# A change to a kernel

A Trainium2 kernel in raw Bass. Each change is traced through the code before it is run; then its result is given, and at the end why.

## The inputs

From the reference program:

~~~python
D_MODEL = 1024
BATCH = 1
SEQ = 1024
DEPTH = 1
HEAD_DIM = 64
ATTN_HEADS = 8
ATTN_KV_HEADS = 2
ATTN_GROUP = ATTN_HEADS // ATTN_KV_HEADS
RET_HEADS = 8
ATTN_WIDTH = ATTN_HEADS * HEAD_DIM
KV_WIDTH = ATTN_KV_HEADS * HEAD_DIM
RET_WIDTH = RET_HEADS * HEAD_DIM
MIX_WIDTH = ATTN_WIDTH + RET_WIDTH
IN_PROJ = ATTN_WIDTH + 2 * KV_WIDTH + 4 * RET_WIDTH
WINDOW = 128
BLOCK = 128
RET_CHUNK = 128
ROPE_THETA = 10000.0
D_FF = -(-8 * D_MODEL // (3 * 256)) * 256
EPS = 1e-6
NEG_INF = -1e30
DIL_GROUPS = ((128, 1), (512, 4), (2048, 16))
N_GROUPS = 3
HEADS_PER_GROUP = 4
N_ATTN_HEADS = N_GROUPS * HEADS_PER_GROUP
ATTN_W = N_ATTN_HEADS * HEAD_DIM
ATTN_OUT_W = HEADS_PER_GROUP * HEAD_DIM
BLK = 128
SGU_CHUNK = 128
SGU_GROUPS = 4
SGU_W = 512
SGU_GROUP_W = SGU_W // SGU_GROUPS
N_BRANCH = 2
IN_W = 3 * ATTN_W + 2 * SGU_W + N_BRANCH * D_MODEL
MEM_LEN = 256
MEM_HEADS = 4
MEM_HEAD_DIM = 128
MEM_W = MEM_HEADS * MEM_HEAD_DIM
D_FF_2 = -(-8 * D_MODEL // (3 * 256)) * 256
def setup_inputs(seed=0):
    out = dict(first_inputs(seed))
    for name, value in second_inputs(seed + 1).items():
        if name != "x":
            out[name + "_2"] = value
    return out
def setup_inputs(seed=0):
    import zlib
    import numpy as np
    out = dict(_drawn_inputs(seed))
    spreads = {}
    factors = {'q_norm_w': 8.0,
     'k_norm_w': 8.0,
     'attn_sink': 8.0,
     'ret_norm_w': 6.138,
     'ffn_norm_w': 3.774,
     'g_mix_2': 6.577,
     'b_gate_2': 4.126,
     'g_sgu_2': 8.0,
     'g_cross_2': 8.0,
     'g_mem_2': 8.0,
     'g_ffn_2': 13.162}
    for name, (base, spread) in spreads.items():
        noise = np.random.default_rng([zlib.crc32(name.encode()), seed]).standard_normal(out[name].shape)
        drawn = base * np.exp(spread * noise) if base else spread * noise
        out[name] = __import__('jax').numpy.asarray(drawn.astype(out[name].dtype))
    for name, factor in factors.items():
        out[name] = (out[name] * factor).astype(out[name].dtype)
    return out
~~~

## The kernel

This version passes the check below. Parts that the changes do not touch are left out, as marked.

~~~python
from contextlib import ExitStack
import numpy as np
import concourse.bass as bass
from concourse import mybir
F32 = mybir.dt.float32
F32R = mybir.dt.float32r
ACT = mybir.ActivationFunctionType
ALU = mybir.AluOpType
AX = mybir.AxisListType
P = 128
S = 1024
D = 1024
KT = D // P
# ... lines 14 to 20 left out
U_Q1, U_K1, U_V1, U_RK, U_RV, U_RQ, U_RG = 0, 4, 5, 6, 10, 14, 18
# ... lines 22 to 45 left out
def ffn_tables():
    done, slot, freed, piece = {}, {}, [], {}
    n = 0
    for kind, b in SEQ:
# ... lines 50 to 72 left out
DONE, SLOT, FREED, PIECE, N_DONE = ffn_tables()
# ... lines 74 to 78 left out
V_N1, V_F1, V_GMIX, V_GCROSS, V_GMEM, V_GFFN, V_GFIN = (8 * i for i in range(7))
V_BGATE = 56
V_QN, V_KN = 72, 73
# ... lines 82 to 128 left out
class Count:
    def __init__(self, sem, n=0):
        self.sem, self.n, self.reg, self.per = sem, n, None, 0
# ... lines 132 to 142 left out
    uses, seen = [], [0] * 6
# ... lines 144 to 154 left out
def program(nc, xT, memT, ws, vec, cst, rope, bias, wsp, bsg, outT):
    ctx = ExitStack()
    uses = stage_bank_uses()
    def sem(name):
        return ctx.enter_context(nc.semaphore(name))
    with ctx:
        def sb(stack, name, shape, dt=F32):
            return stack.enter_context(nc.sbuf_tensor(name, shape, dt))
        with ExitStack() as st:
            XH = sb(st, "XH", [P, KT, S], F32R)
            XL = sb(st, "XL", [P, KT, S], F32R)
        with ExitStack() as st:
            CST2 = sb(st, "CST2", [P, NCONST - C_DIF1])
            DT = sb(st, "DT", [P, 2, 4, P])
# ... lines 169 to 174 stand in the diff
            KZ = sb(st, "KZ", [P, 2, 8, 64])
            QX = sb(st, "QX", [P, 2, 2, 4, P])
            SI = sb(st, "SI", [P, 2, 2, 4, P])
        sb(ctx, "moving_place", [P, 2 * KT * S])
        WRAW = sb(ctx, "WRAW", [P, 2, 1024])
# ... lines 180 to 185 stand in the diff
        XX = sb(ctx, "XX", [P, 2048])
        STAT = sb(ctx, "STAT", [P, 96])
        with ExitStack() as st:
            RK = sb(st, "RK", [P, 4, S])
            RV = sb(st, "RV", [P, NB, 512])
            RQ = sb(st, "RQ", [P, 4, S])
            RG = sb(st, "RG", [P, 4, S])
# ... lines 193 to 195 left out
            ROPE = sb(st, "ROPE", [P, 2, S])
# ... lines 197 to 200 left out
        with ExitStack() as st:
            H = sb(st, "H", [P, KT, S])
# ... lines 203 to 244 left out
        PS = ctx.enter_context(nc.psum_tensor("PS", [P, 8, HALF], F32))
        SB, OB, MB = 4, 6, 7
        IDENT, BD, ONES = (CST[:, c:c + P] for c in (C_ID, C_BD, C_ONE))
        def v(col, n=1):
            return VEC[:, col:col + n]
        def half(h):
            return slice(h * HALF, (h + 1) * HALF)
# ... lines 252 to 254 left out
        vec_in, x_in, rope_in, mask_in, cst2_in, xr_in = map(sem, ("vec_in", "x_in", "rope_in", "mask_in", "cst2_in", "xr_in"))
        x_in2, bias_in0, bias_in1, sgu_in, mem_in = map(sem, ("x_in2", "bias_in0", "bias_in1", "sgu_in", "mem_in"))
        h_out, y_out = map(sem, ("h_out", "y_out"))
        x_part = [sem(f"x_part{q}") for q in range(4)]
        raw_in = [sem("raw_in0"), sem("raw_in1")]
        hi_split, unit_split = map(sem, ("hi_split", "unit_split"))
        full = [sem(f"bank{b}_full") for b in range(6)]
        free = [sem(f"bank{b}_free") for b in range(6)]
        scaled, x_high, x_split = map(sem, ("scaled", "x_high", "x_split"))
        squared, summed = map(sem, ("squared", "summed"))
        col_sum, root, inv_root, spread = map(sem, ("col_sum", "root", "inv_root", "spread"))
        m_full, m_free = map(sem, ("m_full", "m_free"))
        sq_ready, proj_done, rot_read = map(sem, ("sq_ready", "proj_done", "rot_read"))
        scores, masked, negmax, exped, probs = map(sem, ("scores", "masked", "negmax", "exped", "probs"))
        turned, pt_ready, pv_done, o_out = map(sem, ("turned", "pt_ready", "pv_done", "o_out"))
        act_step, dve_step = map(sem, ("act_step", "dve_step"))
        vec_ready = sem("vec_ready")
        r_tab_d, r_tab_a = map(sem, ("r_tab_d", "r_tab_a"))
# ... lines 273 to 279 stand in the diff
        p1_copied, u2_made, c11_made, v_made, c22_made, w_made, c21_made, c12_made = map(sem, (
            "p1_copied", "u2_made", "c11_made", "v_made", "c22_made", "w_made", "c21_made", "c12_made"))
        th_made, gate_mul, hid_made, hid_high, hid_low, h_added = map(sem, (
            "th_made", "gate_mul", "hid_made", "hid_high", "hid_low", "h_added"))
        diffs, rescaled = map(sem, ("diffs", "rescaled"))
        gelu_sq, gelu_arg, gelu_th, v_root, v_ready, w_masked = map(sem, (
            "gelu_sq", "gelu_arg", "gelu_th", "v_root", "v_ready", "w_masked"))
        ya_val, ya_high, ya_split, ys_val, ys_high, ys_split, mix_read, merged = map(sem, (
            "ya_val", "ya_high", "ya_split", "ys_val", "ys_high", "ys_split", "mix_read", "merged"))
        h_back = [sem(f"h_back{i}") for i in range(4)]
        mem_sq, mem_sum, mem_root, mem_inv, mem_spread, mem_val, mem_high, mem_split = map(sem, (
            "mem_sq", "mem_sum", "mem_root", "mem_inv", "mem_spread", "mem_val", "mem_high", "mem_split"))
        vm_turned, vm_copied, final = map(sem, ("vm_turned", "vm_copied", "final"))
        block = ctx.enter_context(nc.Block())
        XS_N1, XS_Y1, XS_F1, XS_GMIX, XS_MG, XS_CR, XS_YC, XS_F2 = 0, 16, 32, 48, 64, 80, 96, 104
        def slots(u0, u1):
            return ([(u0, 0), (u0 + 1, 0), (u0, 1), (u0 + 1, 1)]
                    + [(u, h) for u in range(u0 + 2, u1) for h in range(2)])
        SLOTS1 = slots(0, U_WO1)
        KIND1 = "qqqqkv" + "rrrr" + "vvvv" + "RRRR" + "gggg"
        def window(b):
            k0 = max(b - 1, 0)
# ... lines 302 to 307 stand in the diff
            return t[:, 4 * (q % 2):4 * (q % 2) + 4, half(q // 2)]
        def x_squares(q):
            return (XX[:] if q % 2 == 0 else ROOM[:]).rearrange("p (k t) -> p k t", k=4)
        def r_squares(n):
            return (ACC[:, 0], ACC[:, 1], SQ[:, 0], SQ[:, 1])[n % 4]
# ... lines 313 to 316 left out
        def unit_done(eng, u):
            eng.wait_ge(full[2 * (u % 2) + 1], u // 2 + 1)
# ... lines 319 to 404 left out
        def _(sp):
# ... lines 406 to 418 left out
            def ffn(f, u0):
                for r in range(N_PIECE):
                    kind, b, q = PIECE_OF[r]
                    if r < 4:
                        sp.wait_ge(unit_split, 2 * (u0 - 1 + r // 2))
# ... lines 424 to 447 left out
        def _(pool):
            def split_unit(i, j, wait_used):
                pool.wait_ge(raw_in[j], 16 * i + 16)
                if wait_used:
                    pool.wait_ge(full[2 * j + 1], i)
# ... lines 453 to 457 left out
            pool.wait_ge(vec_in, 32)
# ... lines 459 to 464 left out
            pool.wait_ge(proj_done, 26)
# ... lines 466 to 489 left out
            def fast(f, b):
# ... lines 491 to 497 left out
                pool.tensor_tensor(S1, a21, a22, ALU.add).then_inc(w_sum, 1)
# ... lines 499 to 514 left out
            def ffn(f, u0):
# ... lines 516 to 526 left out
                for n in range(8):
                    pool.wait_ge(squared, base + n + 1)
                    pool.wait_ge(summed, base + n)
                    pool.tensor_tensor(ACC[:, 0], ACC[:, 0], SQ[:, n % 2], ALU.add).then_inc(summed, 1)
# ... lines 531 to 545 left out
        def _(pe):
            nm = Count(m_full)
            def products(bank, j, kts, rh, rl, wcol=0, cols=HALF, hook=None, split=None):
# ... lines 549 to 558 left out
                last.then_inc(full[bank], 1)
            def unit_half(u, h, hook=None):
# ... lines 561 to 563 left out
                products(bank, j, range(KT), lambda kt: XH[:, kt, half(h)], lambda kt: XL[:, kt, half(h)], hook=hook,
                         split=None if h else 2 * u + 2)
            def first_units(u0, xs, k=None, between=None):
                for h in range(2):
                    for u in (u0, u0 + 1):
# ... lines 569 to 583 stand in the diff
                            if h == 0 and kt in (0, 4):
                                pe.wait_ge(unit_split, 2 * u + 1 + kt // 4)
                            pe.wait_ge(x_high, xs + 8 * h + kt + 1)
                            pe.matmul(PS[:, bank], WH[:, j, w], XH[:, kt, half(h)], start=(kt == 0), stop=False)
                            pe.matmul(PS[:, bank], WL[:, j, w], XH[:, kt, half(h)], start=False, stop=False)
                            pe.wait_ge(x_split, xs + 8 * h + kt + 1)
                            last = pe.matmul(PS[:, bank], WH[:, j, w], XL[:, kt, half(h)], start=False, stop=(kt == KT - 1))
                            if kt == KT - 1:
                                last.then_inc(full[bank], 1)
            def norm_sums(k, h):
                pe.wait_ge(summed, 2 * h + 2 if not k else 16 * k + 4 if h else 16 * k - 4 if k in (2, 5) else 16 * k + 3)
                for b in range(4 * h, 4 * h + 4):
                    last = pe.matmul(PS[:, MB, b:b + 1], ACC[:, b // 4, blk(b % 4)], ONES[:, 0:1], start=True, stop=True)
                last.then_inc(col_sum, 1)
            def norm_spread(k, h):
                pe.wait_ge(inv_root, 2 * k + h + 1)
                for b in range(4 * h, 4 * h + 4):
                    last = pe.matmul(PS[:, OB + h, blk(b % 4)], STAT[:, 8 + b:9 + b].to_broadcast((P, P)), IDENT,
                                     start=True, stop=True)
                last.then_inc(spread, 1)
            def last_unit(u, k, kts=range(KT), rh=None, rl=None):
                j = u % 2
                for h in range(2):
                    def hook(kt):
                        if h == 1 and kt == kts[len(kts) // 2]:
                            norm_sums(k, 0)
                    bank = 2 * j + h
                    pe.wait_ge(free[bank], uses[u][bank])
                    products(bank, j, kts, rh[h] if rh else (lambda kt: XH[:, kt, half(h)]),
                             rl[h] if rl else (lambda kt: XL[:, kt, half(h)]), hook=hook, split=None if h else 2 * u + 2)
# ... lines 614 to 622 stand in the diff
                if s == 0:
                    pe.wait_ge(proj_done, 10)
                if s == 1:
                    pe.wait_ge(masked, 1)
# ... lines 627 to 643 left out
            def values1(s):
# ... lines 645 to 650 left out
                for kt in range(nk):
                    for hh in range(2):
                        last = pe.matmul(PS[64 * hh:64 * hh + 64, OB, 0:P], V1[:, k0 + kt, 64 * hh:64 * hh + 64],
                                         PT1[:, kt, blk(hh)], start=(kt == 0), stop=(kt == nk - 1))
                last.then_inc(pv_done, 1)
            def after1(g):
                u, h = SLOTS1[g]
# ... lines 658 to 666 stand in the diff
                    pe.wait_ge(free[bank], uses[u][bank] + 1)
                    pe.wait_ge(m_free, nm.n)
                    for b in range(4):
# ... lines 670 to 676 stand in the diff
                s = g - 12
                if s >= 0:
                    scores1(s)
                def hook(kt):
# ... lines 681 to 687 stand in the diff
                if s >= 1:
                    values1(s - 1)
            turn1(31)
            values1(31)
            def r_turn(t):
                c = r_chunk(t)
                if t == 0:
# ... lines 695 to 698 left out
                    pe.wait_ge(proj_done, 26)
# ... lines 700 to 769 left out
            for c in range(NB):
# ... lines 771 to 775 left out
                r_outs(c)
                if c == 4:
                    r_sums(0)
# ... lines 779 to 788 stand in the diff
                first_units(u0, xs, between=between)
                with pe.Fori(1, 3) as i:
                    for j in range(2):
                        loop_unit(u0, i, j)
                for h in range(2):
                    unit_half(u0 + 6, h)
                last_unit(u0 + 7, k)
            def loop_unit(u0, i, j, kts=range(KT), rh=None, rl=None, hwait=None):
                for h in range(2):
                    bank = 2 * j + h
                    pe.wait_ge(free[bank], i + uses[u0][bank])
                    products(bank, j, kts, rh[h] if rh else (lambda kt: XH[:, kt, half(h)]),
                             rl[h] if rl else (lambda kt: XL[:, kt, half(h)]),
                             hook=hwait(h) if hwait else None,
                             split=None if h else 4 * i + 2 * (u0 + j + 1) if len(kts) > 4 else 4 * i + 2 * (u0 + j) + 1)
            def ffn(f, u0, xs, k):
# ... lines 805 to 810 left out
                def plain(b):
                    first = 4 * b
                    if b == 0:
                        for bank in range(4):
                            pe.wait_ge(free[bank], uses[u0][bank])
                    else:
                        pe.wait_ge(x_split, xs + 16)
                        pe.wait_ge(free[4], uses[u0][4])
                        pe.wait_ge(free[5], uses[u0][5])
                    for h in range(2):
                        for kt in range(KT):
# ... lines 822 to 824 left out
                            for m in range(2):
# ... lines 826 to 834 left out
                                if b == 0:
                                    pe.wait_ge(x_split, xs + 8 * h + kt + 1)
# ... lines 837 to 932 left out
            def through_mb(k, n):
# ... lines 934 to 948 left out
                if item[0] == "v":
                    u = U_G[item[1]] + 4 + item[2]
                    src = [ACC[:, item[3], blk(c)] for c in range(4)]
# ... lines 952 to 954 left out
                else:
# ... lines 956 to 958 left out
                    src = [ACC[:, h, blk(c)] for c in range(4)]
# ... lines 960 to 1097 left out
            def cross_out(n, second, h):
# ... lines 1099 to 1103 left out
                if n == 0:
                    pe.wait_ge(x_split, XS_YC + 4 * h + 4)
# ... lines 1106 to 1128 left out
        def _(act):
# ... lines 1130 to 1135 left out
            def norm_root(k, h):
                if h == 0:
                    load_sqrt()
                act.wait_ge(col_sum, 2 * k + h + 1)
                act.activation(STAT[:, 4 * h:4 * h + 4], PS[:, MB, 4 * h:4 * h + 4], ACT.Sqrt, scale=1.0 / D,
                               bias=v(V_EPS)).then_inc(root, 1)
            def high(dst, src, scale=1.0):
                act.activation(dst, src, ACT.Copy, scale=scale).then_inc(x_high, 1)
                nx.n += 1
            def norm_high(k, first=0, last=16):
                for n in range(first, last):
                    if n == 2 and k != 3:
                        norm_root(k, 1)
                    act.wait_ge(scaled, nsc.n + 1)
                    nsc.n += 1
                    high(XH[:, n % 8, half(n // 8)], XX[:, (n % 2) * HALF:(n % 2 + 1) * HALF])
            def square(t, h, bank, use):
                act.wait_ge(free[bank], use + 1)
                act.wait_ge(summed, nsq.n - 1)
                act.activation(SQ[:, nsq.n % 2], H[:, t, half(h)], ACT.Square).then_inc(squared, 1)
                nsq.n += 1
            def last_squares(u, k):
                for t in (6, 7):
                    for h in range(2):
                        bank = 2 * ((u + t) % 2) + h
                        square(t, h, bank, uses[u + t][bank])
                        if (t, h) == (7, 0):
                            norm_root(k, 0)
            act.dma_start(VEC[:], vec).then_inc(vec_in, 16)
            act.dma_start(CST[:], cst[:, 0:NKEEP]).then_inc(vec_in, 16)
# ... lines 1166 to 1219 stand in the diff
                if kind in "qk":
# ... lines 1221 to 1227 stand in the diff
                    nm.n += 1
                    src = PS[:, MB].rearrange("p (a b) -> p a b", a=4)
                    if u == U_V1:
                        dst = V1[:, 4 * h:4 * h + 4, :]
                    else:
                        dst = RV[:, 4 * h:4 * h + 4, blk(u - U_RV)]
                    act.activation(dst, src, ACT.Copy).then_inc(m_free, 1)
# ... lines 1235 to 1243 left out
            def copy_turned1(s):
                nk = window(s // 4)[1]
                act.wait_ge(turned, s + 1)
                if s >= 1:
                    act.wait_ge(pv_done, s)
# ... lines 1249 to 1264 stand in the diff
            act.wait_ge(x_split, 16)
            act.activation(GC[:, 0], v(V_LF, 4), ACT.Exp, scale=float(P))
            act.activation(GC[:, 1], v(V_LB, 4), ACT.Exp, scale=float(P))
            act.activation(ZT[:, 0], v(V_LFB, 8), ACT.Exp, scale=v(V_ZF))
            act.activation(ZT[:, 1], v(V_LBB, 8), ACT.Exp, scale=v(V_ZB)).then_inc(r_tab_a, 1)
            act.wait_ge(cst2_in, 16)
            for d in range(2):
                for j in range(4):
                    c = (C_XF, C_XB)[d] - C_DIF1
                    last = act.activation(XI[:, d, j], CST2[:, c:c + P], ACT.Exp, scale=v((V_LF, V_LB)[d] + j))
# ... lines 1275 to 1277 left out
            def r_copy(c):
                act.wait_ge(r_out, c + 1)
                act.activation(RQ[0:64, :, blk(c)], PS[0:64, OB].rearrange("p (a b) -> p a b", a=4), ACT.Copy)
                act.activation(RQ[64:128, :, blk(c)], PS[64:128, OB + 1].rearrange("p (a b) -> p a b", a=4),
                               ACT.Copy).then_inc(r_copied, 1)
            def r_square(h):
                if h:
                    act.wait_ge(r_sum, 1)
                else:
                    act.wait_ge(r_copied, 4)
                    act.wait_ge(m_full, nm.n)
# ... lines 1289 to 1292 left out
            def r_roots(h):
                act.wait_ge(r_sum, h + 1)
                act.activation(r_stat(h), PS[:, 3 + h, 0:32], ACT.Sqrt, scale=1.0 / 64, bias=v(V_EPS)).then_inc(r_root, 1)
# ... lines 1296 to 1302 left out
            for n in range(16):
                kt, h = n % 8, n // 8
                if n == 4:
                    r_square(1)
                    act.dma_start(H[:, 0:4], xT[:, 0:4]).then_inc(x_in, 16)
                    act.dma_start(H[:, 4:8], xT[:, 4:8]).then_inc(x_in2, 16)
# ... lines 1309 to 1313 left out
            def residual(u0, k):
                if k is None:
                    return
                with act.Fori(0, 3) as i:
                    nsq.loop(i, 4)
                    for j in range(2):
                        for h in range(2):
                            bank = 2 * j + h
                            act.wait_ge(free[bank], i + (uses[u0][bank] + 1))
                            act.wait_ge(summed, nsq.at(1))
                            act.activation(SQ[:, h], H[:, 2 * i + j, half(h)], ACT.Square).then_inc(squared, 1)
# ... lines 1325 to 1327 left out
            def vm_copy(n):
                act.wait_ge(vm_turned, n + 1)
                act.activation(VM[:, :, blk(n)], PS[:, 4, 0:2 * P].rearrange("p (a b) -> p a b", a=2),
                               ACT.Copy).then_inc(vm_copied, 1)
            def ffn(f, k):
                hid, bases = 44 * f, N_DONE * f
                def high_part(s):
# ... lines 1335 to 1343 left out
                    act.activation(WHS[:, s % 4], weight(s), ACT.Copy).then_inc(w_high, 1)
# ... lines 1345 to 1348 left out
                def tanh(b, h, src):
                    if b:
                        act.wait_ge(hid_low, hid + 2 * (b - 1) + h + 1)
                    act.activation(TH2[:, h], src, ACT.Tanh, scale=0.5).then_inc(th_made, 1)
                def hidden_high(b, h):
                    act.wait_ge(hid_made, hid + 2 * b + h + 1)
                    act.activation(HH[:, b % 2, half(h)], TH2[:, h], ACT.Copy).then_inc(hid_high, 1)
                def t_highs(kt):
                    base = 16 * f + 4 * kt
                    act.wait_ge(t_made, base + 1)
                    act.activation(XH[:, kt, half(1)], XX[:, 0:HALF], ACT.Copy).then_inc(t_high, 1)
                    act.wait_ge(t_made, base + 4)
                    for n, at in ((1, 2), (2, 0), (3, 4)):
                        act.activation(TR[:, kt, at], XX[:, HALF * n:HALF * (n + 1)], ACT.Copy).then_inc(t_high, 1)
# ... lines 1363 to 1388 left out
                for kind, b in SEQ[2:]:
                    if kind == "fast":
                        at, first = FAST * f + b - 2, 4 * (b % 2)
                        for name in GROUPS:
                            done = DONE[kind, b, name]
                            high_parts(done)
                            act.wait_ge(prod, bases + done)
                            if name == "P1":
                                act.wait_ge(gate_mul, hid + 2 * b - 1)
                                act.activation(P1C, PS[:, first], ACT.Copy).then_inc(p1_copied, 1)
# ... lines 1399 to 1409 left out
                    for o in range(16):
                        high_parts(DONE[kind, b, o])
                        if b == DOWNS - 1:
                            act.wait_ge(h_added, 16 * DOWNS * f + 16 * b + o + 1)
                            act.wait_ge(summed, nsq.n - 1)
                            t, h = down_tile(b, o)
                            act.activation(SQ[:, nsq.n % 2], H[:, t, half(h)], ACT.Square).then_inc(squared, 1)
# ... lines 1417 to 1434 left out
            def evacuate2(k):
# ... lines 1436 to 1440 left out
                if kind in "qkv":
# ... lines 1442 to 1449 left out
                    src = d.rearrange("p (j r) -> p j r", r=(1, 4, 16)[g])
                    act.activation(by_residue(dst, h, g), src, ACT.Copy,
                                   scale=0.125 if kind == "q" else 1.0).then_inc(free[bank], 1)
# ... lines 1453 to 1483 left out
            def copy_mb(k, n):
# ... lines 1485 to 1489 left out
                src = PS[:, MB].rearrange("p (a b) -> p a b", a=4)
# ... lines 1491 to 1497 left out
            for k in range(57):
                done = [k - 1] if k else []
# ... lines 1500 to 1544 left out
            for i in range(1, 8):
                for n in range(2):
                    u = U_GATE + 3 * i + n
                    for h in range(2):
                        bank = 2 * (u % 2) + h
                        act.wait_ge(full[bank], uses[u][bank] + 1)
# ... lines 1551 to 1554 left out
            for n in range(16):
# ... lines 1556 to 1559 left out
                if n == 7:
                    unit_done(act, U_GATE + 23)
                    for q in range(4):
                        act.dma_start(H[:, 2 * q:2 * q + 2], H_DRAM[:, 2 * q:2 * q + 2]).then_inc(h_back[q], 16)
                    act.dma_start(MT[:], memT).then_inc(mem_in, 16)
                high(XH[:, n % 8, half(n // 8)], mg(n % 8)[:, half(n // 8)], scale=0.5)
            def memory_key(n):
                u = MEM_UNITS[n]
                bank = 2 * (u % 2) + 1
                act.wait_ge(full[bank], uses[u][bank] + 1)
                act.activation(KM[:, n], PS[:, bank, 0:MEM], ACT.Copy).then_inc(free[bank], 1)
            act.wait_ge(mem_in, 16)
            act.activation(XX[:], MT[:].rearrange("p a b -> p (a b)"), ACT.Square).then_inc(mem_sq, 1)
            for t in range(8):
# ... lines 1574 to 1579 left out
                if t == 1:
                    act.wait_ge(mem_sum, 1)
                    act.activation(STAT[:, 40:42], PS[:, MB, 0:2], ACT.Sqrt, scale=1.0 / D, bias=v(V_EPS)).then_inc(mem_root, 1)
                if t == 3:
                    act.wait_ge(mem_val, 1)
                    act.activation(MH[:].rearrange("p a b -> p (a b)"), XX[:], ACT.Copy).then_inc(mem_high, 1)
# ... lines 1586 to 1588 left out
            for n in range(3, 8):
# ... lines 1590 to 1593 left out
                else:
                    act.wait_ge(full[bank], uses[u][bank] + 1)
                    if n == 4:
                        act.wait_ge(col_sum, 8)
                    if n >= 6:
                        act.wait_ge(vm_turned, n - 5)
                    act.activation(ACC[:, u % 2, 0:MEM], PS[:, bank, 0:MEM], ACT.Copy).then_inc(free[bank], 1)
# ... lines 1601 to 1605 left out
            for n in range(4):
                for h in range(2):
                    u = U_CQ + n
                    bank = 2 * (u % 2) + h
                    act.wait_ge(full[bank], uses[u][bank] + 1)
                    act.activation(CQ[:, n, half(h)], PS[:, bank], ACT.Copy, scale=128 ** -0.5).then_inc(free[bank], 1)
# ... lines 1612 to 1616 left out
            for c in range(18):
# ... lines 1618 to 1625 left out
                if c >= 2:
# ... lines 1627 to 1630 left out
                    act.activation(pt3(a), PS[:, 4 + a % 2].rearrange("p (a b) -> p a b", a=2),
                                   ACT.Copy).then_inc(pt_ready, 1)
# ... lines 1633 to 1645 left out
            for q in range(4):
                h, kts = q // 2, slice(4 * (q % 2), 4 * (q % 2) + 4)
                act.wait_ge(final, 4 * q + 4)
                act.dma_start(outT[:, kts, half(h)], H[:, kts, half(h)]).then_inc(y_out, 16)
            act.wait_ge(y_out, 64)
        @block.vector
        def _(dve):
# ... lines 1653 to 1660 left out
            def add_squares():
                h = nsm.n % 2
                dve.wait_ge(squared, nsm.at() + 1)
                dve.tensor_tensor(ACC[:, h], ACC[:, h], SQ[:, h], ALU.add).then_inc(summed, 1)
# ... lines 1665 to 1667 left out
            def low(dst, src, hi, scale=None):
                dve.wait_ge(x_high, nx.n + 1)
                nx.n += 1
                if scale is None:
                    ins = dve.tensor_tensor(dst, src, hi.bitcast(F32), ALU.subtract)
                else:
                    ins = dve.scalar_tensor_tensor(out=dst, in0=src, scalar=scale, in1=hi.bitcast(F32),
                                                   op0=ALU.mult, op1=ALU.subtract)
                ins.then_inc(x_split, 1)
            def norm_inverse(k, h):
                dve.wait_ge(root, 2 * k + h + 1)
                dve.reciprocal(STAT[:, 8 + 4 * h:12 + 4 * h], STAT[:, 4 * h:4 * h + 4]).then_inc(inv_root, 1)
            def norm_scale(k, gain):
                for n in range(17):
                    if n < 16:
                        kt, h = n % 8, n // 8
                        if n == 2:
                            norm_inverse(k, 1)
                        if kt == 0:
                            dve.wait_ge(spread, 2 * k + h + 1)
                        if nx.n:
                            dve.wait_ge(x_split, nx.n)
                        dve.scalar_tensor_tensor(out=XX[:, (n % 2) * HALF:(n % 2 + 1) * HALF], in0=H[:, kt, half(h)],
                                                 scalar=v(gain + kt), in1=PS[:, OB + h], op0=ALU.mult,
                                                 op1=ALU.mult).then_inc(scaled, 1)
                        nsc.n += 1
                    if n:
                        m = n - 1
                        if n == 16:
                            dve.wait_ge(scaled, nsc.n)
                        low(XL[:, m % 8, half(m // 8)], XX[:, (m % 2) * HALF:(m % 2 + 1) * HALF],
                            XH[:, m % 8, half(m // 8)])
            dve.wait_ge(vec_in, 32)
            lf = VEC[:, V_LF:V_LF + 8]
            lfb = VEC[:, V_LFB:V_LFB + 16]
            dve.scalar_tensor_tensor(out=lf, in0=lf, scalar=-1.0, in1=lf, op0=ALU.mult, op1=ALU.min)
# ... lines 1704 to 1725 stand in the diff
                kind = KIND1[u]
                a, r = ACC[:, g % 2], SQ[:, g % 2]
                if kind == "v":
# ... lines 1729 to 1739 stand in the diff
                    link(dve.tensor_tensor(a, a, r, ALU.add))
                    dve.wait_ge(m_free, g + 1)
                    link(dve.reciprocal(rt, rt))
                    dst = K1[:, half(h)] if kind == "k" else Q1[:, u, half(h)]
                    if kind == "q":
                        dve.scalar_tensor_tensor(out=dst, in0=a, scalar=0.125, in1=rt, op0=ALU.mult,
                                                 op1=ALU.mult).then_inc(proj_done, 1)
                    else:
                        dve.tensor_tensor(dst, a, rt, ALU.mult).then_inc(proj_done, 1)
                else:
                    dst = RK[:, u - U_RK, half(h)] if kind == "r" else RQ[:, u - U_RQ, half(h)]
                    dve.tensor_tensor(dst, a, r, ALU.add).then_inc(proj_done, 1)
            def stat(s, c, n=2):
                return STAT[:, 16 + 12 * (s % 2) + c:16 + 12 * (s % 2) + c + n]
            def soft1a(s):
# ... lines 1755 to 1765 left out
                dve.tensor_tensor(p, PS[:, SB:SB + 2, 0:nk], XX[:, off:off + nk].unsqueeze(1).broadcast_to((P, 2, nk)),
                                  ALU.add).then_inc(masked, 1)
# ... lines 1768 to 1773 left out
            def soft1b(s):
                nk = window(s // 4)[1] * P
                dve.wait_ge(exped, s + 1)
                link(dve.tensor_tensor(stat(s, 6), stat(s, 6), stat(s, 8), ALU.add))
# ... lines 1778 to 1780 left out
                    last = dve.tensor_scalar(p, p, stat(s, 10 + hh, 1), None, ALU.mult)
                last.then_inc(probs, 1)
            def attn_out1(s):
# ... lines 1784 to 1798 stand in the diff
                link(dve.tensor_scalar(DT[:, hh, j], CST2[:, 0:P], v(V_LFB + n), None, ALU.mult))
                ins = dve.scalar_tensor_tensor(out=DT[:, hh, j], in0=CST2[:, P:2 * P], scalar=v(V_LBB + n),
                                               in1=DT[:, hh, j], op0=ALU.mult, op1=ALU.add)
# ... lines 1802 to 1879 left out
            def add_result(t, h, bank, use):
                dve.wait_ge(full[bank], use + 1)
                x = H[:, t, half(h)]
                dve.tensor_tensor(x, x, PS[:, bank], ALU.add).then_inc(free[bank], 1)
            def residual(u0, k=None):
                sums = k is not None
                with dve.Fori(0, 3 if sums else 4) as i:
                    if sums:
                        nsm.loop(i, 4)
                    for j in range(2):
                        for h in range(2):
                            bank = 2 * j + h
                            dve.wait_ge(full[bank], i + (uses[u0][bank] + 1))
                            t = H[:, 2 * i + j, half(h)]
                            dve.tensor_tensor(t, t, PS[:, bank], ALU.add).then_inc(free[bank], 1)
                            if sums:
                                dve.wait_ge(squared, nsm.at() + 1)
                                dve.tensor_tensor(ACC[:, h], ACC[:, h], SQ[:, h], ALU.add).then_inc(summed, 1)
# ... lines 1898 to 1907 left out
            def ffn(f, k, gain):
                hid, bases = 44 * f, N_DONE * f
                for n in range(17):
                    if n < 16:
# ... lines 1912 to 1914 left out
                        if kt == 0:
                            dve.wait_ge(spread, 2 * k + h + 1)
                        dve.scalar_tensor_tensor(out=scaled_input(kt, h), in0=H[:, kt, half(h)], scalar=v(gain + kt),
                                                 in1=PS[:, OB + h], op0=ALU.mult, op1=ALU.mult).then_inc(scaled, 1)
# ... lines 1919 to 1925 left out
                def t_sums(kt):
# ... lines 1927 to 1938 left out
                    dve.tensor_tensor(XL[:, kt, half(1)], t1, XH[:, kt, half(1)].bitcast(F32), ALU.subtract).then_inc(t_split, 1)
# ... lines 1940 to 2314 left out
~~~

## The check

Each version is built for the chip and then run in the instruction-level simulator with its race detector on. The run must end, and the outputs must be finite and agree with the reference within bounds. A version can fail by a data race, a semaphore race, a deadlock, NaN or inf, wrong values, a read of memory that it has not written, or a refusal by the build. The simulator fills memory that was never written with NaN and refuses most reads of bytes that still belong to an earlier tile.

## Change 1, to the kernel above

~~~diff
--- before.py
+++ after.py
@@ -169,6 +169,7 @@
             XI = sb(st, "XI", [P, 2, 4, P])
             ZT = sb(st, "ZT", [P, 2, 8])
             GC = sb(st, "GC", [P, 2, 4])
+            sb(st, "to_64_bytes", [P, 8])
             BST = sb(st, "BST", [P, NB, 4, 64])
             FST = sb(st, "FST", [P, 2, 4, 64])
             TST = sb(st, "TST", [P, 4, 64])
@@ -180,6 +181,7 @@
         WH = sb(ctx, "WH", [P, 2, 1024], F32R)
         WL = sb(ctx, "WL", [P, 2, 1024], F32R)
         VEC = sb(ctx, "VEC", [P, NVEC])
+        sb(ctx, "as_the_weights", [P, 40])
         CST = sb(ctx, "CST", [P, NKEEP])
         ACC = sb(ctx, "ACC", [P, 2, HALF])
         SQ = sb(ctx, "SQ", [P, 2, HALF])
@@ -273,7 +275,7 @@
         r_turned, r_kz, r_kv, r_state, r_qx, r_in, r_si, r_out, r_copied = map(sem, (
             "r_turned", "r_kz", "r_kv", "r_state", "r_qx", "r_in", "r_si", "r_out", "r_copied"))
         r_sq, r_sum, r_root, r_inv, r_spread, r_norm = map(sem, ("r_sq", "r_sum", "r_root", "r_inv", "r_spread", "r_norm"))
-        gate_th = sem("gate_th")
+        gate_th, gated, turned_heads, rst_made = map(sem, ("gate_th", "gated", "turned_heads", "rst_made"))
         prod, w_sum, w_high, w_high0, w_low = map(sem, ("prod", "w_sum", "w_high", "w_high0", "w_low"))
         t_made, t_high, t_split = map(sem, ("t_made", "t_high", "t_split"))
         raw_ring = [sem(f"raw_ring{q}") for q in range(6)]
@@ -302,6 +304,11 @@
             return k0, min(b + 2, NB) - k0
         def prob(s):
             return XX[:, 768 * (s % 2):768 * (s % 2) + 768].rearrange("p (a b) -> p a b", a=2)
+        RST = [RG[:, 3, half(h)] for h in range(2)]
+        PD, MF = [], []
+        for g in range(44):
+            PD.append((PD[-1] if PD else 0) + (KIND1[SLOTS1[g][0]] in "qkrR"))
+            MF.append((MF[-1] if MF else 0) + (KIND1[SLOTS1[g][0]] in "qkv"))
         def r_chunk(t):
             return 7 - t if t < 7 else t - 7
         def x_piece(t, q):
@@ -569,15 +576,15 @@
                         bank = 2 * (u % 2) + h
                         if uses[u][bank]:
                             pe.wait_ge(free[bank], uses[u][bank])
-                    lag = 3 if h or k == 3 else 0
+                    lag = 3 if h or k == 3 or u0 == 0 else 0
                     for m in range(KT + lag):
                         for u, kt in ((u0, m), (u0 + 1, m - lag)):
                             if not 0 <= kt < KT:
                                 continue
                             if k is not None and h == 0 and u == u0 and kt == 3:
                                 norm_spread(k, 1)
-                            if between is not None and h == 0 and u == u0:
-                                between(kt)
+                            if between is not None and u == u0:
+                                between(h, kt)
                             j = u % 2
                             bank = 2 * j + h
                             w = blk(kt)
@@ -614,9 +621,6 @@
                 norm_spread(k, 0)
                 norm_sums(k, 1)
             pe.wait_ge(vec_in, 32)
-            norm_sums(0, 0)
-            norm_spread(0, 0)
-            norm_sums(0, 1)
             def scores1(s):
                 b, j = s // 4, s % 4
                 k0, nk = window(b)
@@ -658,9 +662,11 @@
                 bank = 2 * (u % 2) + h
                 kind = KIND1[u]
                 if kind in "qk":
-                    pe.wait_ge(free[bank], uses[u][bank] + 1)
+                    pe.wait_ge(turned_heads, PD[g])
                     if nm.n:
                         pe.wait_ge(m_free, nm.n)
+                    else:
+                        pe.wait_ge(rst_made, 2)
                     pe.matmul(PS[:, MB], BD, XX[:, (g % 2) * HALF:(g % 2 + 1) * HALF], start=True, stop=True).then_inc(m_full, 1)
                     nm.n += 1
                 elif kind == "v":
@@ -670,7 +676,13 @@
                         last = pe.transpose(PS[:, MB, blk(b)], ACC[:, g % 2, blk(b)], IDENT)
                     last.then_inc(m_full, 1)
                     nm.n += 1
-            first_units(0, XS_N1, 0)
+            def first_norm(h, kt):
+                if (h, kt) == (1, 0):
+                    norm_sums(0, 0)
+                if (h, kt) == (1, 3):
+                    norm_spread(0, 0)
+            first_units(0, XS_N1, between=first_norm)
+            norm_sums(0, 1)
             done = 0
             for g in range(4, 44):
                 u, h = SLOTS1[g]
@@ -681,7 +693,9 @@
                     nonlocal done
                     if kt == 4 and s >= 1:
                         turn1(s - 1)
-                    if done < g and (kt == 6 if g > 12 else kt == 7 or kt in (2, 5) and done < g - 1):
+                    if (g, kt) == (4, 2):
+                        norm_spread(0, 1)
+                    elif done < g - 1 and (kt == 6 if g > 12 else kt in (2, 5)):
                         after1(done)
                         done += 1
                 unit_half(u, h, hook=hook)
@@ -779,10 +793,10 @@
                 if c >= 5:
                     r_spreads(c - 5)
             r_spreads(3)
-            def second_half(kt):
-                if kt == 2:
+            def second_half(h, kt):
+                if (h, kt) == (0, 2):
                     r_sums(1)
-                if kt == 6:
+                if (h, kt) == (0, 6):
                     for n in range(4, 8):
                         r_spreads(n)
             def residual(u0, xs, k, between):
@@ -1166,54 +1180,56 @@
             for q in range(4):
                 act.dma_start(x_piece(H, q), x_piece(xT, q)).then_inc(x_part[q], 16)
             act.dma_start(ROPE[:], rope).then_inc(rope_in, 16)
-            for q in range(4):
+            def x_highs(q):
                 act.wait_ge(x_part[q], 16)
+                for i in range(4):
+                    kt, h = 4 * (q % 2) + i, half(q // 2)
+                    high(XH[:, kt, h], H[:, kt, h], v(V_N1 + kt))
+            def x_square(q):
                 if q >= 2:
                     act.wait_ge(summed, q - 1)
                 act.activation(x_squares(q), x_piece(H, q), ACT.Square).then_inc(squared, 1)
-                if q == 2:
-                    act.wait_ge(vec_in, 32)
-                    norm_root(0, 0)
+            def rst_copy(h):
+                act.wait_ge(spread, h + 1)
+                act.activation(RST[h], PS[:, OB + h], ACT.Copy).then_inc(rst_made, 1)
+            act.wait_ge(vec_in, 32)
+            x_highs(0)
+            x_highs(1)
+            x_square(0)
+            x_square(1)
+            x_highs(2)
+            x_highs(3)
+            x_square(2)
+            norm_root(0, 0)
+            x_square(3)
             nsq.n = 4
-            norm_high(0)
-            act.wait_ge(x_split, 16)
+            rst_copy(0)
+            act.wait_ge(summed, 4)
             act.dma_start(XX[:, 1536:1920], cst[:, C_MASK:C_MASK + 3 * P]).then_inc(mask_in, 16)
-            pd = []
-            for g in range(44):
-                kind = KIND1[SLOTS1[g][0]]
-                pd.append((pd[-1] if pd else 0) + (kind in "qkrR"))
-            mf = []
-            for g in range(44):
-                kind = KIND1[SLOTS1[g][0]]
-                mf.append((mf[-1] if mf else 0) + (kind in "qkv"))
             def evacuate1(g):
                 u, h = SLOTS1[g]
                 p = g % 2
                 bank = 2 * (u % 2) + h
                 kind = KIND1[u]
-                d = PS[:, bank]
-                act.wait_ge(full[bank], uses[u][bank] + 1)
-                if g >= 2 and pd[g - 2]:
-                    act.wait_ge(proj_done, pd[g - 2])
-                if g >= 2 and KIND1[(g - 2) // 2] == "v":
-                    act.wait_ge(m_full, mf[g - 2])
+                d = ACC[:, p]
                 if kind == "v":
-                    act.activation(ACC[:, p], d, ACT.Copy).then_inc(free[bank], 1)
-                elif kind == "g":
-                    if KIND1[(g - 2) // 2] == "g":
-                        ob = 2 * (((g - 2) // 2) % 2) + h
-                        act.wait_ge(free[ob], uses[(g - 2) // 2][ob] + 1)
-                    act.activation(ACC[:, p], d, ACT.Tanh, scale=0.5).then_inc(gate_th, 1)
+                    return
+                act.wait_ge(free[bank], uses[u][bank] + 1)
+                if g >= 2 and PD[g - 2]:
+                    act.wait_ge(proj_done, PD[g - 2])
+                if kind == "g":
+                    if g - 2 >= 2 * U_RG:
+                        act.wait_ge(gated, g - 2 - 2 * U_RG + 1)
+                    act.activation(SQ[:, p], d, ACT.Tanh, scale=0.5).then_inc(gate_th, 1)
                 else:
-                    scale = {"q": v(V_QN), "k": v(V_KN), "r": 0.125, "R": 1.0}[kind]
-                    act.activation(ACC[:, p], d, ACT.Copy, scale=scale)
+                    scale = {"r": 0.125, "R": 1.0}.get(kind)
                     for r in range(4):
                         src = slice(32 * (r ^ 1), 32 * (r ^ 1) + 32)
                         sc = scale if kind in "rR" else VEC[src, V_QN + (kind == "k"):V_QN + (kind == "k") + 1]
-                        last = act.activation(SQ[32 * r:32 * r + 32, p], PS[src, bank], ACT.Copy, scale=sc)
+                        last = act.activation(SQ[32 * r:32 * r + 32, p], ACC[src, p], ACT.Copy, scale=sc)
                     if kind in "qk":
                         last = act.activation(XX[:, p * HALF:(p + 1) * HALF], d, ACT.Square)
-                    last.then_inc(free[bank], 1)
+                    last.then_inc(turned_heads, 1)
             def after1(g):
                 u, h = SLOTS1[g]
                 kind = KIND1[u]
@@ -1221,7 +1237,7 @@
                     act.wait_ge(m_full, nm.n + 1)
                     nm.n += 1
                     if g:
-                        act.wait_ge(proj_done, pd[g - 1])
+                        act.wait_ge(proj_done, PD[g - 1])
                     act.activation(XX[:, 1024:1536], PS[:, MB], ACT.Sqrt, scale=1.0 / 64, bias=v(V_EPS)).then_inc(m_free, 1)
                 elif kind == "v":
                     act.wait_ge(m_full, nm.n + 1)
@@ -1249,16 +1265,20 @@
                 flat = PS[:, SB:SB + 2, :].rearrange("p a b -> p (a b)")
                 act.activation(PT1[:].rearrange("p a b -> p (a b)")[:, 0:nk * 2 * P], flat[:, 0:nk * 2 * P],
                                ACT.Copy).then_inc(pt_ready, 1)
-            for g in range(45):
-                if g:
+            for g in range(46):
+                if g == 2:
+                    norm_root(0, 1)
+                if 1 <= g < 45:
                     evacuate1(g - 1)
+                if g == 2:
+                    rst_copy(1)
                 s = g - 12
                 if 0 <= s < 32:
                     exps1(s)
-                if s >= 1:
+                if 1 <= s < 33:
                     copy_turned1(s - 1)
-                if g:
-                    after1(g - 1)
+                if g >= 2:
+                    after1(g - 2)
             unit_done(act, U_WO1 - 1)
             act.dma_start(CST2[:], cst[:, C_DIF1:NCONST]).then_inc(cst2_in, 16)
             act.wait_ge(vec_ready, 1)
@@ -1704,22 +1724,45 @@
             dve.scalar_tensor_tensor(out=lfb, in0=lfb, scalar=-1.0, in1=lfb, op0=ALU.mult, op1=ALU.min)
             dve.tensor_scalar(v(V_SINK, 8), v(V_SINK, 8), -1.0, None, ALU.mult)
             dve.tensor_scalar(v(V_BGATE, 16), v(V_BGATE, 16), 0.5, None, ALU.mult).then_inc(vec_ready, 1)
-            for q in range(4):
+            def x_lows(q):
+                for i in range(4):
+                    kt, h = 4 * (q % 2) + i, half(q // 2)
+                    low(XL[:, kt, h], H[:, kt, h], XH[:, kt, h], v(V_N1 + kt))
+            def x_sums(q):
                 dve.wait_ge(squared, q + 1)
                 sq, acc = x_squares(q), ACC[:, q // 2]
                 link(dve.tensor_tensor(sq[:, 0:2], sq[:, 0:2], sq[:, 2:4], ALU.add))
                 a = sq[:, 0]
                 if q % 2:
+                    dve.wait_ge(summed, q)
                     link(dve.tensor_tensor(acc, acc, a, ALU.add))
                     a = acc
                 dve.tensor_tensor(acc, a, sq[:, 1], ALU.add).then_inc(summed, 1)
-                if q % 2 == 0:
-                    dve.wait_ge(summed, q + 1)
-                if q == 2:
-                    norm_inverse(0, 0)
+            x_lows(0)
+            x_lows(1)
+            x_sums(0)
+            x_sums(1)
+            x_lows(2)
+            x_lows(3)
+            x_sums(2)
+            norm_inverse(0, 0)
+            x_sums(3)
             nsm.n = 4
-            norm_scale(0, V_N1)
             dve.wait_ge(rope_in, 16)
+            def rooted1(g):
+                u, h = SLOTS1[g]
+                bank = 2 * (u % 2) + h
+                dve.wait_ge(full[bank], uses[u][bank] + 1)
+                dve.wait_ge(rst_made, h + 1)
+                if g < 2:
+                    dve.wait_ge(col_sum, g + 1)
+                elif KIND1[SLOTS1[g - 2][0]] == "v":
+                    dve.wait_ge(m_full, MF[g - 2])
+                elif KIND1[SLOTS1[g - 2][0]] == "g":
+                    dve.wait_ge(gated, g - 2 - 2 * U_RG + 1)
+                else:
+                    dve.wait_ge(proj_done, PD[g - 2])
+                dve.tensor_tensor(ACC[:, g % 2], PS[:, bank], RST[h], ALU.mult).then_inc(free[bank], 1)
             def finish1(g):
                 u, h = SLOTS1[g]
                 bank = 2 * (u % 2) + h
@@ -1729,11 +1772,16 @@
                     return
                 if kind == "g":
                     dve.wait_ge(gate_th, g - 2 * U_RG + 1)
-                    dve.scalar_tensor_tensor(out=RG[:, u - U_RG, half(h)], in0=a, scalar=1.0, in1=PS[:, bank],
-                                             op0=ALU.add, op1=ALU.mult).then_inc(free[bank], 1)
+                    dve.scalar_tensor_tensor(out=RG[:, u - U_RG, half(h)], in0=r, scalar=1.0, in1=a,
+                                             op0=ALU.add, op1=ALU.mult).then_inc(gated, 1)
                     return
-                dve.wait_ge(free[bank], uses[u][bank] + 1)
-                dve.tensor_tensor(a, a, ROPE[:, 0, half(h)], ALU.mult)
+                dve.wait_ge(turned_heads, PD[g])
+                if kind == "R":
+                    dve.tensor_tensor(a, a, ROPE[:, 0, half(h)], ALU.mult)
+                else:
+                    scale = {"q": v(V_QN), "k": v(V_KN), "r": 0.125}[kind]
+                    dve.scalar_tensor_tensor(out=a, in0=a, scalar=scale, in1=ROPE[:, 0, half(h)], op0=ALU.mult,
+                                             op1=ALU.mult)
                 link(dve.tensor_tensor(r, r, ROPE[:, 1, half(h)], ALU.mult))
                 if kind in "qk":
                     rt = XX[:, 1024:1536]
@@ -1784,15 +1832,19 @@
                 b, j = s // 4, s % 4
                 dve.wait_ge(pv_done, s + 1)
                 dve.tensor_copy(Q1[:, j, blk(b)], PS[:, OB, 0:P]).then_inc(o_out, 1)
-            for g in range(45):
+            for g in range(46):
                 s = g - 12
+                if g == 2:
+                    norm_inverse(0, 1)
+                if 1 <= g < 45:
+                    rooted1(g - 1)
                 if 0 <= s < 32:
                     soft1a(s)
-                if g:
-                    finish1(g - 1)
+                if g >= 2:
+                    finish1(g - 2)
                 if 0 <= s < 32:
                     soft1b(s)
-                if s >= 1:
+                if 1 <= s < 33:
                     attn_out1(s - 1)
             def r_decay(n):
                 j, hh = n // 2, n % 2
~~~

### Trace

1. Hunks in order.
 - Padding: `to_64_bytes` [P, 8] among the small retention tables, `as_the_weights` [P, 40] after `VEC`.
 - Semaphores `gated`, `turned_heads`, `rst_made` join `gate_th`.
 - `RST` is two halves of `RG[:, 3]`; `PD` and `MF` are prefix counts of `proj_done` and `m_full` over 44 slots.
 - `first_units`: lag 3 also for `u0 == 0`; `between(h, kt)` is called in both halves.
 - The opening norm calls on PE go; `after1` waits `turned_heads` and `rst_made`; `first_norm`, a call after `first_units` and a hook at (4, 2) place the sums and spreads.
 - `second_half` takes `(h, kt)`.
 - ACT: `x_highs`, `x_square` and `rst_copy` replace `norm_high(0)`; `evacuate1` reads `ACC`; `after1` lags by two.
 - DVE: `x_lows`, `x_sums` and `rooted1` replace `norm_scale(0)`; `finish1` lags by two.

2. Space. The first pad lies inside the region under `moving_place`, which holds 16384 floats. The printed tables there come to about 10000 floats (DT 1024, XI 1024, BST 2048, QX 2048, SI 2048, KZ 1024 and smaller ones). `CST2` has an unprinted width. The other pad is 160 bytes. The full SBUF total cannot be formed; growth is small.

3. Algebra. XH and XL now split `H * v(V_N1 + kt)`, without the per-token inverse root. `rooted1` multiplies each product by `RST[h]`, the spread inverse root over tokens, which is the column axis of the bank. Row scaling commutes with the projection. For q/k, the old ACC had the head gain and the square was of raw data; now the square is of ACC and `finish1` applies `v(V_QN)` or `v(V_KN)`. For "r" the 0.125 is applied to both `a` and the rotated copy. For the gate, `r` is the tanh and `a` the value. All match.

4. Early order. ACT waits `vec_in` 32, then highs 0 to 7, squares 0 and 1, highs 8 to 15, square 2, `norm_root(0, 0)`, square 3. DVE does lows 0 to 7, sums 0 and 1, lows 8 to 15, sum 2, `norm_inverse(0, 0)`, sum 3. Can ACT stall at `col_sum` 1? PE issues `norm_sums(0, 0)` at (1, 0), after its first half, needing `x_split` 8 and `summed` 2. Neither depends on `norm_root`. Then (1, 3) waits `inv_root` 1: DVE needs `squared` 3, issued before `norm_root`. No cycle. With lag 3 PE wants `unit_split` 3 at m=3 before 2 at m=4; the count is monotone, so that is harmless.

5. Square buffers. `x_square(2)` rewrites XX after `summed` 1, `x_square(3)` rewrites ROOM after `summed` 2; those increments follow the last reads of sums 0 and 1. For odd q, `dve.wait_ge(summed, q)` orders the accumulator: q=1 waits 1, q=3 waits 3. The mask DMA into XX 1536:1920 waits `summed` 4, past sum 2's read.

6. MB and OB. OB is 6 and MB is 7, so `norm_spread(0, 1)` writes all of MB. Does it overwrite sums still needed? It waits `inv_root` 2, which follows ACT's read through `root` 2. `rst_copy(1)` waits `spread` 2, and PE's first q matmul into MB waits `rst_made` 2. `norm_sums(0, 1)` starts after `norm_spread(0, 0)`, which waited `inv_root` 1, so ACT's read of columns 0:4 is over; PSUM banks do not collide here.

7. First trips. `rooted1(0)` needs `full[0]` 1, `rst_made` 1 and `col_sum` 1: ACC[:, 0] has been read by the sums. `rooted1(1)` is slot (1, 0), bank 2, ACC[:, 1], and waits `col_sum` 2. In DVE trip 2 `norm_inverse(0, 1)` comes first; ACT trip 2 runs `norm_root(0, 1)` before `evacuate1(1)` and `rst_copy(1)`. PE at g=4 needs `free[0]` 1 from `rooted1(0)`, then `inv_root` 2, both reachable. At kt=5 `after1(0)` waits `turned_heads` 1 and `rst_made` 2. ACT `after1(0)` then gives `m_free` 1, DVE finishes slot 0, and `rooted1(2)` with `proj_done` 1 and `rst_made` 2 frees bank 1 for PE g=5. That closes.

8. PE's `done` count. g=4 ends at 1, g=5 at 3, g=6 at 5, g=7 at 6, then g−1 each trip: g=11 at 10, g=12 at 11, g=13 at 12 (kt=6). `scores1(0)` at g=12 waits `proj_done` 10; slots 0 to 9 have had their `after1`, so `finish1(9)` in DVE trip 11 can end. At g=6, kt=5, `after1(4)` needs `turned_heads` 5: `rooted1(4)` needs `full[0]` 2 from PE g=4 and `proj_done` 3 from `finish1(2)`, whose `m_free` 3 comes from `after1(2)` in PE g=5. No cycle.

9. The v slots. `after1(10)` at PE g=12 waits `free`, now incremented by `rooted1(10)`. `rooted1(12)` reuses ACC[:, 0] after `m_full` MF[10]=11, reached at g=12. `rooted1(13)` waits 12, reached at g=13, kt=6. ACT trip 13 needs `turned` 1 from kt=4 and then `m_full` 12 from kt=6. `values1` waits are partly left out; ACT's `m_free` 12 does not depend on `values1(0)`, so waiting for it would not cycle.

10. Reuse of SQ and XX. `evacuate1(g)` waits `proj_done` PD[g-2], which follows DVE's reads of SQ and, through `m_free`, PE's read of XX. `turned_heads` sits on the last ACT read of ACC, and the Trainium skill describes ScalarE as strict FIFO. `soft1a(0)` writes XX in DVE trip 12, after `finish1(9)` in trip 11.

11. Gates. Slot 36 is the first. `evacuate1(38)` waits `gated` 1, `evacuate1(43)` waits `gated` 6 (slot 41). `rooted1` uses the same counts. RST lives in RG[:, 3]: does a gate result overwrite it too soon? Slots 42 and 43 write it. `finish1(42)` follows `rooted1(42)` through `free`, then `gate_th`, and writes only half 0; `rooted1(43)` reads half 1 and `finish1(43)` comes a trip later. Safe.

12. Aliases. H begins where RK begins and covers RK and RV (32 KiB), so RG[:, 3] is clear of H. ROOM's declaration is left out; whether it meets RG[:, 3] while sum 3 still reads it cannot be shown. Other callers of `between` are likewise partly unprinted; the printed one was changed.

13. Counts and legality. `x_high` and `x_split` still total 16. `scaled` loses 16 on both sides: each printed use goes through `nsc`. `free` still gets one increment per slot, now all from DVE. `rooted1` has one PSUM input, as the Trainium skill requires of VectorE. ACT's shifted copies read ACC and VEC at the same partitions. The tails run to g=45 with `1 <= s < 33` guards, so no step past 31 is issued.

14. Weighing. No printed line gives a fault. The riskiest access is `rst_copy(1)` out of MB, closed by `pe.wait_ge(rst_made, 2)`; next is RST inside RG, closed by the `free` and `gate_th` chain. What remains is unseen: ROOM's place and the space total. The forecast is a pass.

Verdict before the run: it passes the check (chance of passing: 80 in 100).

### Result

The version passed the check.

## Why change 1 passed

A near version deadlocked:

~~~text
DeadlockException: Deadlock detected!
simulate(): machine quiescent with 49 timeline(s) still parked — deadlock:
  core 0 I-16937: parked on SemWait { wait: SyncWait { sync_type: semaphore, id: 129, ant_name: Some("bank2_free"), wait_mode: sem_ge_imm, wait_value: Some(1), wait_reg: None }, receive_overhead_ns: 8 }
  core 0 I-20860: parked on SemWait { wait: SyncWait { sync_type: semaphore, id: 139, ant_name: Some("root"), wait_mode: sem_ge_imm, wait_value: Some(2), wait_reg: None }, receive_overhead_ns: 7 }
[cut]
~~~

From that version to this one:

~~~diff
--- before.py
+++ after.py
@@ -1267,8 +1267,9 @@
                                ACT.Copy).then_inc(pt_ready, 1)
             for g in range(46):
+                if g == 2:
+                    norm_root(0, 1)
                 if 1 <= g < 45:
                     evacuate1(g - 1)
                 if g == 2:
-                    norm_root(0, 1)
                     rst_copy(1)
                 s = g - 12
~~~

The easiest place to break was the hand-over between ACT and DVE in trip 2. DVE runs `norm_inverse(0, 1)`, which waits `root` 2, before `rooted1(1)`. Slot 1 is (1, 0), so `rooted1(1)` gives bank 2 its first `free`, and `evacuate1(1)` on ACT waits for it. `root` 2 comes only from `norm_root(0, 1)` on ACT. So ACT must issue the root first, and `if g == 2: norm_root(0, 1)` ahead of `evacuate1(g - 1)` does so.

The near version called `norm_root(0, 1)` after `evacuate1(1)`. ACT then waited for `rooted1(1)`, which stood behind DVE's wait for a root that ACT had not issued. The message fits: the wait on `bank2_free` 1 (I-16937) is likely `evacuate1(1)`, and the wait on `root` 2 (I-20860) likely `norm_inverse(0, 1)`. It names no engine, and only two of the 49 parked timelines are printed.

The rule comes from the code: each engine's program is in order, so a wait placed before the instruction that feeds it, directly or through another engine, closes a cycle. PE adds no further link: `norm_sums(0, 1)` follows `first_units` and waits `summed` 4, which DVE's `x_sums(3)` gives before its loop.

The trace in hindsight. The forecast was right. Step 7 decided it: it puts `norm_inverse(0, 1)` first in DVE trip 2 and `norm_root(0, 1)` before `evacuate1(1)` on ACT. It does not say that the reverse ACT order closes a cycle, and step 14 ranks `rst_copy(1)` out of MB as the riskiest access instead.



Step 2 left the space total open and step 12 left ROOM's place open, both on left-out lines; step 9 left part of the `values1` waits open. The pass settles that the build found space and that the simulator's run met no race or deadlock there. It says nothing about the chip.

To carry over. When work moves between two in-order engines that hand values back and forth within one loop trip, write both engines' orders for that trip side by side and check that no wait stands ahead of the instruction that the other engine needs to satisfy it.
